# A change to a kernel

A Trainium2 kernel in raw Bass. Each change is traced through the code before it is run; then its result is given, and at the end why.

## The inputs

From the reference program:

~~~python
D_MODEL = 1024
BATCH = 1
SEQ = 1024
DEPTH = 2
CHUNK = 64
HEAD_DIM = 64
A_Q_HEADS = 8
A_KV_HEADS = 2
A_WINDOW = 128
A_WINDOW_CHUNKS = A_WINDOW // CHUNK
B_HEADS = 8
SB_BLOCK = 128
C_HEADS = 16
C_LEFT_CHUNKS = 8
C_REL_CLIP = 256
C_REL_SIZE = (CHUNK - 1) + C_REL_CLIP + 1
T5_BUCKETS = 32
T5_MAX_DIST = 128
N_GROUPS = 4
EXPERTS_PER_GROUP = 8
N_EXPERTS = N_GROUPS * EXPERTS_PER_GROUP
D_EXPERT = 512
MOE_TOP_K = 2
MOE_BLOCK = 128
DEEPNORM_ALPHA = (2 * DEPTH) ** 0.25
DEEPNORM_BETA = (8 * DEPTH) ** -0.25
LN_EPS = 1e-5
NEG_INF = -1e30
N_EVEN = (DEPTH + 1) // 2
N_ODD = DEPTH // 2
A_Q_W = A_Q_HEADS * HEAD_DIM
A_KV_W = A_KV_HEADS * HEAD_DIM
B_W = B_HEADS * HEAD_DIM
AB_SPLIT_SIZES = (A_Q_W, A_KV_W, A_KV_W, B_W, B_W, B_W)
AB_IN = sum(AB_SPLIT_SIZES)
AB_OUT = A_Q_W + B_W
C_W = C_HEADS * HEAD_DIM
kernel_name = "hybrid_swa_stickbreak_chunkattn_hmoe"
_drawn_inputs = setup_inputs
def setup_inputs(seed: int = 0) -> dict:
    key = jax.random.key(seed)
    ks = jax.random.split(key, 18)
    f32 = jnp.float32
    nrm = lambda k, shape, sc: jax.random.normal(k, shape, f32) * sc
    return {
        "x": nrm(ks[0], (BATCH, SEQ, D_MODEL), 1.0),
        "ab_w_in": nrm(ks[1], (N_EVEN, D_MODEL, AB_IN), D_MODEL ** -0.5),
        "ab_w_out": nrm(ks[2], (N_EVEN, AB_OUT, D_MODEL), AB_OUT ** -0.5 * DEEPNORM_BETA),
        "ab_sinks": nrm(ks[3], (N_EVEN, A_Q_HEADS), 0.5),
        "t5_bias": nrm(ks[4], (T5_BUCKETS, A_Q_HEADS), 0.5),
        "c_w_in": nrm(ks[5], (N_ODD, D_MODEL, 3 * C_W), D_MODEL ** -0.5),
        "c_w_out": nrm(ks[6], (N_ODD, C_W, D_MODEL), C_W ** -0.5 * DEEPNORM_BETA),
        "c_rel_bias": nrm(ks[7], (N_ODD, C_HEADS, C_REL_SIZE), 0.5),
        "ln_gain": 1.0 + nrm(ks[8], (DEPTH, 2, D_MODEL), 0.02),
        "ln_bias": nrm(ks[9], (DEPTH, 2, D_MODEL), 0.02),
        "moe_w_group": nrm(ks[10], (DEPTH, D_MODEL, N_GROUPS), D_MODEL ** -0.5),
        "moe_b_group": nrm(ks[11], (DEPTH, N_GROUPS), 0.01),
        "moe_w_router": nrm(ks[12], (DEPTH, N_GROUPS, D_MODEL, EXPERTS_PER_GROUP), D_MODEL ** -0.5),
        "moe_b_router": nrm(ks[13], (DEPTH, N_GROUPS, EXPERTS_PER_GROUP), 0.01),
        "moe_w_gate": nrm(ks[14], (DEPTH, N_EXPERTS, D_MODEL, D_EXPERT), D_MODEL ** -0.5),
        "moe_w_up": nrm(ks[15], (DEPTH, N_EXPERTS, D_MODEL, D_EXPERT), D_MODEL ** -0.5),
        "moe_w_down": nrm(ks[16], (DEPTH, N_EXPERTS, D_EXPERT, D_MODEL), D_EXPERT ** -0.5 * DEEPNORM_BETA),
    }
def setup_inputs(seed=0):
    import zlib
    import numpy as np
    out = dict(_drawn_inputs(seed))
    spreads = {}
    factors = {'ab_sinks': 25.416,
     'c_rel_bias': 2.957,
     'moe_b_group': 17.033,
     'moe_b_router': 7.258,
     't5_bias': 2.956}
    for name, (base, spread) in spreads.items():
        noise = np.random.default_rng([zlib.crc32(name.encode()), seed]).standard_normal(out[name].shape)
        drawn = base * np.exp(spread * noise) if base else spread * noise
        out[name] = jnp.asarray(drawn.astype(out[name].dtype))
    for name, factor in factors.items():
        out[name] = (out[name] * factor).astype(out[name].dtype)
    return out
~~~

## The kernel

This version passes the check below. Parts that the changes do not touch are left out, as marked.

~~~python
import math
from contextlib import ExitStack
import numpy as np
import concourse.bass as bass
import concourse.mybir as mybir
F32 = mybir.dt.float32
F32R = mybir.dt.float32r
BF16 = mybir.dt.bfloat16
I32 = mybir.dt.int32
ALU = mybir.AluOpType
ACT = mybir.ActivationFunctionType
AX = mybir.AxisListType
P = 128
SEQ = 1024
D = 1024
TILES = SEQ // P
CH = D // P
DH = 64
BANK = 512
CHUNK = 64
ALPHA = 4 ** 0.25
LN_EPS = 1e-5
NEG = -1e30
# ... lines 24 to 32 left out
SLOT_W = 4096
KB = 256
AT_X_HI, AT_X_LO, AT_ROWS, AT_WORK = 0, 32, 64, 96
# ... lines 36 to 51 left out
        self.kv, self.kv_from, self.spread = kv, kv_from, spread
# ... lines 53 to 58 left out
        self.m, self.pair = m, pair
# ... lines 60 to 65 left out
class Layer:
    def __init__(self, pairs, first, fills):
        self.pairs = pairs
        self.steps = TILES * len(pairs)
        self.jobs = [Job(m, pairs[n]) for m, n in first]
# ... lines 71 to 79 left out
        halves += [(i, g) for i in range(self.first, len(self.jobs)) for g in range(2)]
        self.nth = {half: n for n, half in enumerate(halves)}
        self.nth_split = {}
        for i, g in halves:
            if self.jobs[i].m != V:
# ... lines 85 to 87 left out
        for i, j in enumerate(self.jobs):
            so_far[self.slot[i]] += 16 * len(j.cols)
            self.landed.append(so_far[self.slot[i]])
        self.pieces = []
        for pair, jobs in zip(pairs, self.fills):
            todo = [(i, g, part) for i in jobs for g in range(2) for part in range(2)]
# ... lines 94 to 99 left out
        for s in range(self.steps):
            pair, t = self.at(s)
            own = {"low": count}
            if t == 0 and (V, pair.n) in self.index:
                own["values"] = count + 1
            if pair.blocks[t] > 4:
                own["high"] = count + 1
            count += len(own)
            self.group.append(own)
    def at(self, s):
        return self.pairs[s // TILES], s % TILES
    def groups_to(self, s):
        return max(self.group[s].values()) + 1
    def needed(self, n):
        return max(self.nth[self.index[Q, n], 1], self.nth[self.index[K, self.pairs[n].kv_from], 1]) + 1
    def before(self, n):
        same = [o.n for o in self.pairs[:n] if o.kv == self.pairs[n].kv]
# ... lines 117 to 137 left out
class Chain:
    def __init__(self, eng, sem, base=0):
        self.eng, self.sem, self.base, self.n = eng, sem, base, 0
    def link(self, ins):
        self.n += 1
        ins.then_inc(self.sem, 1)
        self.eng.wait_ge(self.sem, self.base + self.n)
def build(nc, x, ab_w_in, ab_w_out, ab_sinks, t5_bias, c_w_in, c_w_out, c_rel_bias, ln_gain, ln_bias,
          moe_w_group, moe_b_group, moe_w_router, moe_b_router, moe_w_gate, moe_w_up, moe_w_down, out):
    ctx = ExitStack()
    with ctx:
        def sb(name, shape, dt=F32):
            return ctx.enter_context(nc.sbuf_tensor(name, shape, dt))
        x1_dram = nc.dram_tensor("x1_rows", [SEQ, D], F32).ap()
        x2_dram = nc.dram_tensor("x2_rows", [SEQ, D], F32).ap()
# ... lines 153 to 160 left out
        psum = ctx.enter_context(nc.psum_tensor("psum", [P, 8 * BANK], F32))
        def bank(b, n=1):
            return psum[:, b * BANK:(b + n) * BANK]
# ... lines 164 to 168 left out
        plan = sb("plan", [P, EXTRA + 2], I32)
# ... lines 170 to 180 left out
        def place(kb, elements, dt=F32):
            names[0] += 1
            assert kb * 1024 + elements * (2 if dt == BF16 else 4) <= ARENA_KB * 1024
            return nc.alloc_sbuf_tensor_at(f"arena_{names[0]}", [P, elements], dt, offset=arena0 + int(kb * 1024))[:]
        class Pen:
            def __init__(self, kb):
                self.kb = kb
            def __call__(self, elements, dt=F32):
                a = place(self.kb, elements, dt)
                self.kb += (elements + 7) // 8 * 8 / KB
                return a
        x_hi = place(AT_X_HI, CH * SEQ, F32R).rearrange("p (c t) -> p c t", c=CH)
        x_lo = place(AT_X_LO, CH * SEQ, F32R).rearrange("p (c t) -> p c t", c=CH)
        rows_all = place(AT_ROWS, TILES * D).rearrange("p (t d) -> p t d", t=TILES)
        line_c = place(AT_WORK + 52, LINE_C)
        line_a = place(AT_WORK + 56, LINE_A)
# ... lines 197 to 201 left out
        def lasting_sems(*names):
            return [ctx.enter_context(nc.semaphore(n)) for n in names]
# ... lines 204 to 215 left out
        w_raw = [place(AT_WORK + 4 * m, CH * P) for m in range(3)]
# ... lines 217 to 221 left out
        def fetch_job(eng, layer, i):
            slot = LAYERS[layer].slot[i]
            for c0, w, at in LAYERS[layer].jobs[i].cols:
                eng.dma_start(raw_of(layer, i).rearrange("p (c n) -> p c n", c=CH)[:, :, at:at + w],
                             w_in_of[layer].rearrange("(p c) n -> p c n", c=CH)[:, :, c0:c0 + w]
                             ).then_inc(raw_in[slot], 16)
        first_w_hi = [place(AT_WORK + 89 + 8 * i, CH * P, F32R) for i in range(2)]
        first_w_lo = [place(AT_WORK + 93 + 8 * i, CH * P, F32R) for i in range(2)]
        first_raw = [place(kb, CH * P) for kb in (AT_WORK + 93, AT_WORK + 101, 8)]
        def raw_of(layer, i):
            return first_raw[i] if layer == 1 and i < 3 else w_raw[LAYERS[layer].slot[i]]
        y_chunks = [place(AT_ROWS + 4 * n, SEQ) for n in range(CH)]
        def y_of(layer, n):
            return w_raw[0] if layer == 0 and n == CH - 1 else y_chunks[n]
        out_slots = [place(AT_WORK + 89 + 4 * i, D) for i in range(4)] + w_raw[1:3]
# ... lines 237 to 239 left out
        def fetch_out(sp, layer, c):
            if layer == 0 and c < 4:
                for h in range(2):
                    r0 = c * DH + 256 * h
                    sp.dma_start(out_slots[c][DH * h:DH * (h + 1), :], w_out_of[0][r0:r0 + DH, :]
# ... lines 245 to 251 left out
        def split_hi(act, tile, src):
            return act.copy(tile, src)
        def split_lo(eng, tile, src, high):
            return eng.tensor_tensor(tile, src, high.bitcast(F32), ALU.subtract)
# ... lines 256 to 262 left out
        class Load:
            def __init__(self):
# ... lines 265 to 269 left out
                tab_in, line_ready, ident_ready, turned, hi_kept, lo_kept, sink_in = sems(
                    "tab_in", "line_ready", "ident_ready", "turned", "hi_kept", "lo_kept", "sink_in")
                self.sink_in = sink_in
                self.early = 0
# ... lines 274 to 306 left out
                def scalar(act, split_w, keep_half, first_split):
                    def keep_tile(t):
                        for g in (2 * t, 2 * t + 1):
                            act.wait_ge(turned, g + 1)
                            split_hi(act, cols_of(x_hi, g % 2, g // 2), by_chunk(g % 4)).then_inc(hi_kept, 1)
# ... lines 312 to 330 left out
                def vector(dve, split_w, keep_half):
                    def keep_tile(t):
                        for g in (2 * t, 2 * t + 1):
                            dve.wait_ge(hi_kept, g + 1)
                            split_lo(dve, cols_of(x_lo, g % 2, g // 2), by_chunk(g % 4),
# ... lines 336 to 375 left out
                    turn_tile(6)
                    first_halves(2)
                    turn_tile(7)
                    pe.wait_ge(lo_kept, 2 * TILES)
                self.half_ready = lambda pe: pe.wait_ge(lo_kept, TILES)
                self.sync, self.gpsimd, self.scalar, self.vector, self.tensor = sync, gpsimd, scalar, vector, tensor
        def attention(layer, lead):
            plan = LAYERS[layer]
            n_a = sum(pair.kind == "a" for pair in plan.pairs)
            n_soft = sum(pair.soft for pair in plan.pairs)
            has_b = n_soft < len(plan.pairs)
            soft_steps = n_soft * TILES
            width, ahead = (256, 1) if n_a else (640, 0)
            WK = AT_WORK
            w_hi = first_w_hi + [place(WK + 32, CH * P, F32R)]
            w_lo = first_w_lo + [place(WK + 40, CH * P, F32R)]
# ... lines 392 to 403 stand in the diff
                probs_t = [[pen(SEQ) for _ in range(2)] for _ in range(2)]
                left.append([pen(SEQ), place(AT_ROWS + 28, SEQ)])
                floor = place(WK + 8, SEQ)
                assert pen.kb <= WK + 89
                pen = Pen(WK + 60)
                biased = [pen(width + 8) for _ in range(2)]
                probs_a = [[pen(width + 8) for _ in range(2)] for _ in range(2)]
                assert pen.kb <= WK + 68
                pen = Pen(WK + 84.25)
                bias = [[pen(width) for _ in range(2)] for _ in range(2)]
                assert pen.kb <= WK + 89
            else:
# ... lines 416 to 419 left out
                assert pen.kb <= WK + 89
# ... lines 421 to 425 left out
            (hi_ready, lo_ready, proj_done, hi_kept, proj_kept, o_ready, y_kept, bias_ready, dve_seq, pool_seq,
             consts_ready, s_ready0, s_ready1, s_read0, s_read1, low_ready0, low_ready1, e_ready0, e_ready1,
             p_ready0, p_ready1, t_ready0, t_ready1, t_copied0, t_copied1, bias_in0,
             bias_in1) = sems(*[f"{s}_{layer}" for s in (
                 "hi_ready", "lo_ready", "proj_done", "hi_kept", "proj_kept", "o_ready", "y_kept", "bias_ready",
# ... lines 431 to 436 left out
            t_ready, t_copied = (t_ready0, t_ready1), (t_copied0, t_copied1)
            bias_in = (bias_in0, bias_in1)
            B_TURN, B_PROJ, B_OUT = 4, 6, 7
            def need(eng, sem, n):
                if n > 0:
                    eng.wait_ge(sem, n)
            def probs_of(s, h):
                pair, t = plan.at(s)
                if pair.soft:
                    return probs_a[s % 2][h][:, ahead:]
# ... lines 447 to 452 stand in the diff
                start = 2 * h * BANK + (0 if nk <= BANK else BANK - first)
                return start, [(a, first) for a in range(0, nk, first)]
            def score_cols(pair, t, h):
                start, _ = score_pieces(pair, t, h)
                return psum[:, start:start + pair.blocks[t] * P]
            def high(pair, t):
                return pair.blocks[t] > 4
            def job_bank(i, g):
                return bank(6 + plan.nth[i, g] % 2 if i < plan.first else B_PROJ)
            def half_cols(g):
                return slice(g * BANK, (g + 1) * BANK)
            block = open_block()
            @block.sync
            def _(sp):
                def fetch_bias(n):
                    pair = plan.pairs[n]
# ... lines 469 to 477 left out
                lead.sync(sp)
                fetch_bias(0)
                for n in range(len(plan.pairs)):
                    for at, i in enumerate(plan.fills[n]):
                        need(sp, lo_ready, (i if plan.slot[i - 1] == plan.slot[i] else 1) - lead.early)
                        fetch_job(sp, layer, i)
                        if at == 0 and n + 1 < n_soft:
                            fetch_bias(n + 1)
                sp.wait_ge(proj_done, 2 * len(plan.jobs))
# ... lines 487 to 489 left out
            def _(pe):
                def project(i, g, part):
                    steps = ((w_hi[w_slot(i)], x_hi), (w_hi[w_slot(i)], x_lo), (w_lo[w_slot(i)], x_hi))
                    for a in range(12 * part, 12 * part + 12):
                        k, c = a // CH, a % CH
                        if a == 0:
                            n = plan.nth[i, g]
                            need(pe, proj_kept, n - (1 if n <= 2 * plan.first else 0))
                            need(pe, hi_ready, i + 1 - lead.early)
                            if i == 0 and g == 0:
                                lead.half_ready(pe)
                        if k == 2 and c == 0:
                            need(pe, lo_ready, i + 1 - lead.early)
                        w, xs = steps[k]
                        mm = pe.matmul(job_bank(i, g), w[:, c * P:(c + 1) * P], xs[:, c, half_cols(g)],
                                       start=(a == 0), stop=(a == 23))
                    if part == 1:
                        mm.then_inc(proj_done, 1)
                def scores(s):
                    pair, t = plan.at(s)
                    if t == 0:
                        pe.wait_ge(proj_kept, plan.needed(pair.n))
                    for h in range(2):
                        need(pe, s_read[h], s)
                    b, kv, k0 = pair.n % 2, pair.kv, pair.key0(t)
# ... lines 515 to 526 stand in the diff
                    pair, t = plan.at(s)
                    g = 0 if what == "low" else 1
                    if what == "low":
                        pe.wait_ge(p_ready[h], s + 1)
                    need(pe, t_copied[h], plan.group[s][what])
                    for b in range(4 * g, min(pair.blocks[t], 4 * g + 4)):
                        mm = pe.transpose(bank(B_TURN + h)[:, (b - 4 * g) * P:(b - 4 * g + 1) * P],
                                          probs_of(s, h)[:, b * P:(b + 1) * P], ident[:])
                    mm.then_inc(t_ready[h], 1)
                def turn_values(s, h):
                    pair, _ = plan.at(s)
                    pe.wait_ge(proj_kept, 2 * plan.index[V, pair.n] + 2)
# ... lines 539 to 543 left out
                def apply(s):
                    pair, t = plan.at(s)
# ... lines 546 to 550 left out
                    for b in range(pair.blocks[t]):
                        for h in range(2):
                            mm = pe.matmul(bank(B_OUT)[DH * h:DH * (h + 1), (t % 4) * P:(t % 4 + 1) * P],
                                           v_r[pair.kv][:, (kt + b) * P + DH * h:(kt + b) * P + DH * (h + 1)],
# ... lines 555 to 557 left out
                lead.tensor(pe, project)
# ... lines 559 to 562 left out
                for s in range(plan.steps):
                    pair, t = plan.at(s)
# ... lines 565 to 585 left out
            def keep_turned(eng, copy, s, h, what):
                pair, t = plan.at(s)
# ... lines 588 to 590 left out
                copy(probs_t[s % 2][h][:, a:b], bank(B_TURN + h)[:, 0:b - a]).then_inc(t_copied[h], 1)
            def free_for(eng, i):
                job = plan.jobs[i]
                n = job.pair.n
                if job.m == Q:
                    for h in range(2):
                        need(eng, s_ready[h], TILES * (n - 1))
                elif job.m == K and plan.before(n) is not None:
# ... lines 599 to 601 left out
            def _(act):
                def split_w(i):
                    act.wait_ge(raw_in[plan.slot[i]], raw_before[layer][plan.slot[i]] + plan.landed[i])
                    if i >= plan.first:
                        act.wait_ge(proj_done, plan.nth[i - 2, 1] + 1)
                    act.copy(w_hi[w_slot(i)], raw_of(layer, i)).then_inc(hi_ready, 1)
                def keep_half(i, g):
                    job = plan.jobs[i]
                    b, kv = job.pair.n % 2, job.pair.kv
                    cols = half_cols(g)
                    if job.m != V:
# ... lines 613 to 621 stand in the diff
                    pair, _ = plan.at(s)
                    act.wait_ge(t_ready[h], plan.group[s]["values"] + 1)
                    if plan.before(pair.n) is not None:
                        act.wait_ge(o_ready, TILES * (plan.before(pair.n) + 1))
                    act.copy(v_r[pair.kv][:, half_cols(h)], bank(B_TURN + h)).then_inc(t_copied[h], 1)
                def soft(s, h):
                    pair, t = plan.at(s)
                    nk = pair.blocks[t] * P
                    act.wait_ge(low_ready[h] if pair.kind == "a" else s_read[h], s + 1)
                    if s >= 2:
# ... lines 632 to 635 left out
                def sigmoid(s, h):
                    pair, t = plan.at(s)
# ... lines 638 to 644 left out
                def begin(s):
                    for h in range(2):
                        if plan.at(s)[0].soft:
# ... lines 648 to 650 left out
                lead.scalar(act, split_w, keep_half, lambda: act.wait_ge(lo_ready, 3 - lead.early))
# ... lines 652 to 656 left out
                for s in range(plan.steps):
                    pair, t = plan.at(s)
# ... lines 659 to 662 left out
                    for h in range(2):
                        keep_turned(act, act.copy, s, h, "low")
# ... lines 665 to 667 left out
                    if high(pair, t) and not pair.soft:
                        for h in range(2):
                            keep_turned(act, act.copy, s, h, "high")
# ... lines 671 to 673 left out
            def _(dve):
                chain = Chain(dve, dve_seq)
                def split_w(i):
                    dve.wait_ge(hi_ready, i + 1 - lead.early)
                    split_lo(dve, w_lo[w_slot(i)], raw_of(layer, i), w_hi[w_slot(i)]).then_inc(lo_ready, 1)
                def keep_half(i, g):
                    job = plan.jobs[i]
                    b, kv = job.pair.n % 2, job.pair.kv
                    cols = half_cols(g)
                    if job.m == V:
                        dve.wait_ge(proj_done, plan.nth[i, g] + 1)
# ... lines 685 to 695 stand in the diff
                            for h in range(2):
                                dve.wait_ge(t_ready[h], plan.group[TILES * max(old)]["values"] + 1)
                        if job.pair.soft:
                            dve.tensor_copy(v_t[:, cols], job_bank(i, g)).then_inc(proj_kept, 1)
                        else:
                            value_steps(job.pair, job_bank(i, g), g)
                    if g == 1 and i != plan.first - 1 and plan.first <= i + 2 < len(plan.jobs):
                        split_w(i + 2)
                def value_steps(pair, values, g):
                    a, b = g * BANK, (g + 1) * BANK
                    if g == 0:
# ... lines 707 to 710 left out
                    dve.tensor_tensor(v_t[:, a:b], v_t[:, a:b], values, ALU.subtract).then_inc(proj_kept, 1)
                def lower(s, h):
                    pair, t = plan.at(s)
# ... lines 714 to 729 left out
                def scale(s):
                    pair, t = plan.at(s)
                    for h in range(2):
                        dve.wait_ge(e_ready[h], s + 1)
                        ins = dve.reciprocal(recip[s % 2][h], rowsum[s % 2][h])
                    chain.link(ins)
# ... lines 736 to 738 left out
                def product(s, h):
                    pair, t = plan.at(s)
# ... lines 741 to 748 left out
                    dve.tensor_tensor_scan(left[s % 2][h][:, SEQ - nk:SEQ][:, ::-1], keep[h][:, 0:nk][:, ::-1],
                                           floor[:, SEQ - nk:SEQ][:, ::-1], 1.0, ALU.mult, ALU.max
                                           ).then_inc(p_ready[h], 1)
                def keep_y(s):
                    pair, t = plan.at(s)
# ... lines 754 to 757 left out
                    else:
                        for i in range(4):
                            a = t - 3 + i
                            ins = dve.tensor_scalar(y[:, a * P:(a + 1) * P], bank(B_OUT)[:, i * P:(i + 1) * P],
                                                    last_values[b_of(pair)][:, a:a + 1], None, ALU.add)
                        ins.then_inc(y_kept, 1)
                def begin(s):
                    for h in range(2):
                        if plan.at(s)[0].soft:
# ... lines 767 to 769 left out
                lead.vector(dve, split_w, keep_half)
                if n_a:
                    dve.wait_ge(lead.sink_in, 16)
# ... lines 773 to 776 left out
                if plan.at(0)[0].soft:
                    scale(0)
                split_w(plan.first + 1)
                for s in range(plan.steps):
                    pair, t = plan.at(s)
# ... lines 782 to 785 left out
                    if s + 1 < plan.steps and plan.at(s + 1)[0].soft:
# ... lines 787 to 796 left out
            def _(pool):
                lead.gpsimd(pool)
                chain = Chain(pool, pool_seq)
                for n in range(n_soft):
                    pool.wait_ge(bias_in[n % 2], 32 * (n // 2 + 1))
                    first = CHUNK if n_a else 0
                    for h in range(2):
# ... lines 804 to 806 left out
                        ins = pool.memset(bias[n % 2][h][CHUNK:P, width - first - CHUNK:width], NEG)
                    ins.then_inc(bias_ready, 1)
                if has_b:
                    pool.wait_ge(lo_ready, 3)
                    pool.wait_ge(bias_ready, n_soft)
                    chain.link(pool.memset(floor, 0.0))
                    pool.affine_select(out=floor[:, SEQ - P:SEQ], in_=floor[:, SEQ - P:SEQ],
# ... lines 814 to 841 left out
        AT_W_HI, AT_W_LO = AT_WORK + 12, AT_WORK + 44
        class MixerOut:
            def __init__(self, layer, moe):
                self.layer, self.moe = layer, moe
                n = f"_m{layer}"
                w_hi = place(AT_W_HI, CH * D, F32R).rearrange("p (c n) -> p c n", c=CH)
                w_lo = place(AT_W_LO, CH * D, F32R).rearrange("p (c n) -> p c n", c=CH)
                x_t = place(AT_WORK, D)
                gain_bias = place(AT_WORK + 4, 2 * D).rearrange("p (k n) -> p k n", k=2)
# ... lines 851 to 863 left out
                T, G, E = TILES, GROUPS, EXPERTS
# ... lines 865 to 883 left out
                one = place(AT_CHOICE, ENTRIES * E, BF16).rearrange("p (f e) -> p f e", f=ENTRIES)
                rank = place(AT_CHOICE + 1, ENTRIES)
                count_row = place(AT_CHOICE + 1.25, E)
# ... lines 887 to 890 left out
                ended = place(44, EXTRA * E).rearrange("p (j e) -> p j e", j=EXTRA)
# ... lines 892 to 899 left out
                def sync(sp):
# ... lines 901 to 913 left out
                    for cols, src in ((gain_cols, ln_gain), (bias_cols, ln_bias)):
                        sp.dma_start(cols, src[layer, 0:1, :].rearrange("o (p c) -> (o p) c", c=CH)
# ... lines 916 to 923 left out
                    for k, src in enumerate((ln_gain, ln_bias)):
# ... lines 925 to 939 left out
                def tensor(pe):
# ... lines 941 to 959 left out
                    def ranks(g):
# ... lines 961 to 963 left out
                        for i, t in enumerate(ROUTE_GROUPS[g]):
                            cols = rank_bank(g)[:, i * E:(i + 1) * E]
                            mm = pe.matmul(cols, before_bf[:], chosen[:, t, :], start=True, stop=(t == 0))
                            if t > 0:
                                mm = pe.matmul(cols, ones_bf[:], so_far[:, t, :], start=False, stop=True)
# ... lines 969 to 976 left out
                    def product(t, half, c, k, **more):
                        ys, w = ((x_hi, w_hi), (x_lo, w_hi), (x_hi, w_lo))[k]
# ... lines 979 to 1050 left out
                def scalar(act, split_gate):
                    for c in range(CH):
                        split_hi(act, x_hi[:, c, :], y_of(layer, c)).then_inc(yh_kept, 1)
                        act.wait_ge(out_in[c], out_landed[layer][c])
                        split_hi(act, w_hi[:, c, :], out_slots[c]).then_inc(wh_ready, 1)
                    def keep_turned(t):
                        if t >= 1:
                            act.wait_ge(log_ready, t + 1)
                        for half in range(2):
                            act.wait_ge(x_turned, 2 * t + half + 1)
                            act.copy(x_t[:, half * BANK:(half + 1) * BANK], bank(B_TURN + half)).then_inc(x_kept, 1)
# ... lines 1062 to 1074 left out
                def vector(dve):
                    chain = Chain(dve, chain_sem)
                    L = chain.link
                    for c in range(CH):
                        dve.wait_ge(yh_kept, c + 1)
                        split_lo(dve, x_lo[:, c, :], y_of(layer, c), x_hi[:, c, :]).then_inc(yl_kept, 1)
                        dve.wait_ge(wh_ready, c + 1)
                        split_lo(dve, w_lo[:, c, :], out_slots[c], w_hi[:, c, :]).then_inc(wl_ready, 1)
# ... lines 1083 to 1125 left out
                    def choose(g, parts=(0, 1)):
# ... lines 1127 to 1144 left out
                        if 0 in parts:
# ... lines 1146 to 1152 left out
                            for i in range(nt):
                                ins = dve.tensor_tensor(se[:, i, :].rearrange("p (g e) -> p g e", g=G),
# ... lines 1155 to 1172 left out
                        ins = dve.tensor_tensor(chosen[:, ts, :], ones[0], ones[1], ALU.add)
                        for t in group[:-1]:
                            L(ins)
                            ins = dve.tensor_tensor(so_far[:, t + 1, :], so_far[:, t, :], chosen[:, t, :], ALU.add)
                        ins.then_inc(chosen_sent, 1)
                        dve.wait_ge(chosen_sent, g + 1)
                        t = group[-1]
                        ins = dve.tensor_tensor(so_far[:, t + 1, :], so_far[:, t, :], chosen[:, t, :], ALU.add)
                        if g == len(ROUTE_GROUPS) - 1:
                            ins.then_inc(chosen_sent, 1)
# ... lines 1183 to 1242 left out
                    dve.tensor_tensor(gap, m2, m1, ALU.subtract).then_inc(sent, 1)
# ... lines 1244 to 1316 left out
        class Moe:
            def __init__(self, layer):
# ... lines 1319 to 1326 left out
                self.sems = [nc.alloc_semaphore(s + self.n) for s in names]
# ... lines 1328 to 1337 left out
            def half_of(self, e, w, s):
                cols = slice(s * SLOT_W // 2, (s + 1) * SLOT_W // 2)
                return cols, self.src[w][bass.ds(e, 1), :, cols].rearrange("o p n -> (o p) n")
            def fetch_half(self, sp, e, w, s):
                cols, src = self.half_of(e, w, s)
                sp.dma_start(self.raw[w][:, cols], src).then_inc(self.raw_in[w][s], 16)
# ... lines 1344 to 1346 left out
            def run(self, before, combine):
# ... lines 1348 to 1358 left out
                hi_ready, lo_ready, used = (hi0, hi1, hi2), (lo0, lo1, lo2), (gate_done, up_done, down_done)
# ... lines 1360 to 1363 left out
                w_hi, w_lo = self.w_hi, self.w_lo
# ... lines 1365 to 1378 left out
                LAST = EXPERTS - 1
                picks, tail = combine.picks, (combine.tail_hi, combine.tail_lo)
                HALF = SLOT_W // 2
# ... lines 1382 to 1432 left out
                def _(sp):
                    before.sync(sp)
                    sp.wait_ge(lo_ready[GATE], 1 + 2)
                    sp.wait_ge(rows_in[0], 16)
                    self.fetch(sp, 1, GATE)
                    def refill(w, e):
                        for s in range(2):
                            sp.wait_ge(lo_ready[w], 1 + 2 * (e - 1) + s + 1)
# ... lines 1441 to 1450 left out
                    sp.wait_ge(lo_ready[GATE], 1 + 2 * EXPERTS)
                    combine.weights_ahead(sp)
                    sp.wait_ge(lo_ready[UP], 1 + 2 * EXPERTS)
# ... lines 1454 to 1465 left out
                    sp.wait_ge(lo_ready[DOWN], 1 + 2 * EXPERTS)
# ... lines 1467 to 1474 left out
                    def more(j):
# ... lines 1476 to 1478 left out
                        for w in range(3):
                            for s in range(2):
                                cols, src = self.half_of(e, w, s)
                                sp.dma_start(self.x_raw[w][:, cols], src).then_inc(x_raw, 16)
# ... lines 1483 to 1490 left out
                def _(pool):
                    def gather(b, token, sem):
                        pool.indirect_dma_start(out=rows[b], out_offset=None, in_=x1_dram,
                                                in_offset=bass.IndirectOffsetOnAxis(ap=token, axis=0),
                                                bounds_check=SEQ - 1, oob_is_err=False).then_inc(sem, 16)
# ... lines 1496 to 1513 left out
                    def clear_rows():
                        for b in range(2):
                            ins = pool.memset(rows[b], 0.0)
                        ins.then_inc(rows_ready, 1)
# ... lines 1518 to 1565 left out
                def _(pe):
# ... lines 1567 to 1570 left out
                    def gate(e, b, mid=None):
# ... lines 1572 to 1574 left out
                        def wait_lo():
                            if mid:
                                mid()
                            pe.wait_ge(lo_ready[GATE], 1 + 2 * (e + 1))
# ... lines 1579 to 1587 left out
                    def step(e, i, b, last):
# ... lines 1589 to 1593 left out
                        mm_in(pe, UP, b, B_UP, up_hi,
                              lambda: pe.wait_ge(lo_ready[UP], 1 + 2 * (e + 1))).then_inc(up_done, 1)
# ... lines 1596 to 1608 left out
                        mm_down(pe, down_hi, lambda: pe.wait_ge(lo_ready[DOWN], 1 + 2 * (e + 1)),
# ... lines 1610 to 1636 left out
                def _(act):
                    def split_half(w, e, s):
                        act.wait_ge(self.raw_in[w][s], 1 + 16 * (e + 1))
                        cols = slice(s * HALF, (s + 1) * HALF)
                        act.copy(w_hi[w][:, cols], self.raw[w][:, cols]).then_inc(hi_ready[w], 1)
# ... lines 1642 to 1651 left out
                    act.copy(c_hi[0], bank(B_XT, 2)).then_inc(xh_kept, 1)
                    act.wait_ge(xt_ready, 1 + 2)
                    act.copy(c_hi[1], bank(B_XT, 2)).then_inc(xh_kept, 1)
                    split(GATE, 1)
                    def step(e, i, b, last):
# ... lines 1657 to 1663 left out
                        if e > 0 and not last:
                            act.wait_ge(up_done, 1 + e)
                            act.wait_ge(xt_ready, 1 + e + 2)
                            act.copy(c_hi[1 - b], bank(B_XT, 2)).then_inc(xh_kept, 1)
# ... lines 1668 to 1673 left out
                        act.copy(h_hi, bank(B_HT)).then_inc(hh_kept, 1)
# ... lines 1675 to 1677 left out
                        if not last:
                            act.wait_ge(down_done, 1 + e + 1)
                            act.copy(res[b][:, 0:BANK], bank(B_Y)).then_inc(y_act, 1)
                            return
                        act.wait_ge(lo_ready[GATE], 1 + 2 * EXPERTS)
# ... lines 1683 to 1687 left out
                        for s in range(2):
                            act.wait_ge(down_done, ALL_DOWN - 1 + s)
                            act.mul(tail[0][:, s * BANK:(s + 1) * BANK], bank(B_Y + s), w_slot).then_inc(tail_hi, 1)
# ... lines 1691 to 1694 left out
                    def more(j):
                        for w in range(3):
# ... lines 1697 to 1699 left out
                            act.copy(w_hi[w], self.x_raw[w]).then_inc(x_hi_w, 1)
                        act.wait_ge(x_turn, 1 + j + 1)
                        act.copy(c_hi[0], bank(B_XT, 2)).then_inc(x_colh, 1)
# ... lines 1703 to 1705 left out
                        act.copy(h_hi, bank(B_HT)).then_inc(x_hth, 1)
# ... lines 1707 to 1717 left out
                def _(dve):
                    def split_half(w, e, s):
                        cols = slice(s * HALF, (s + 1) * HALF)
                        dve.wait_ge(hi_ready[w], 1 + 2 * e + s + 1)
                        split_lo(dve, w_lo[w][:, cols], self.raw[w][:, cols], w_hi[w][:, cols]
                                 ).then_inc(lo_ready[w], 1)
# ... lines 1724 to 1726 left out
                    def keep_cols(e, b):
                        dve.wait_ge(xh_kept, 1 + e + 1)
                        split_lo(dve, c_lo[b], bank(B_XT, 2), c_hi[b]).then_inc(xl_kept, 1)
# ... lines 1730 to 1738 left out
                    def step(e, i, b, last):
# ... lines 1740 to 1751 left out
                        split_lo(dve, h_lo, bank(B_HT), h_hi).then_inc(hl_kept, 1)
# ... lines 1753 to 1780 left out
                        for s in range(2):
                            cols = slice(s * BANK, (s + 1) * BANK)
                            dve.wait_ge(tail_hi, s + 1)
                            dve.scalar_tensor_tensor(out=tail[1][:, cols], in0=bank(B_Y + s), scalar=w_slot,
                                                     in1=tail[0][:, cols].bitcast(F32), op0=ALU.mult,
                                                     op1=ALU.subtract).then_inc(tail_lo, 1)
                        if not combine.last:
                            combine.make(dve, 0)
                    def place_weights():
                        pairs = slot_rows[:, LAST, 1:2]
# ... lines 1791 to 1805 left out
                    def more(j):
                        for w in range(3):
                            dve.wait_ge(x_hi_w, 1 + 3 * j + w + 1)
                            ins = split_lo(dve, w_lo[w], self.x_raw[w], w_hi[w])
                        ins.then_inc(x_w, 1)
                        dve.wait_ge(x_colh, 1 + j + 1)
                        split_lo(dve, c_lo[0], bank(B_XT, 2), c_hi[0]).then_inc(x_cols, 1)
# ... lines 1813 to 1815 left out
                        split_lo(dve, h_lo, bank(B_HT), h_hi).then_inc(x_htl, 1)
# ... lines 1817 to 1827 left out
        class Combine:
# ... lines 1829 to 1866 left out
            def split_early_hi(self, act, i):
                if not self.last:
                    act.wait_ge(raw_in[i], raw_before[1][i] + LAYERS[1].landed[i])
                    split_hi(act, first_w_hi[i], first_raw[i]).then_inc(early_hi, 1)
# ... lines 1871 to 1876 left out
            def scale_rows(self, act, t):
                self.rows_here(act, t)
                if t not in self.by_vector:
                    ins = self.scale(act, self.firsts, 0, t)
                if t >= MADE:
                    ins = self.scale(act, self.seconds, 1, t)
                ins.then_inc(scaled, 1)
# ... lines 1884 to 1907 left out
            def begin(self):
# ... lines 1909 to 1911 left out
                (summed, added, var_ready, root_ready, scale_ready, normed, gained, shifted, ended, turned,
                 hi_kept, lo_kept, out_done, chain_sem) = sems(*[s + n for s in (
# ... lines 1914 to 1940 left out
                def sum_up(pe, t):
# ... lines 1942 to 1948 left out
                    for s in range(2):
                        cols = slice(s * BANK, (s + 1) * BANK)
                        into = sum_banks(t)[:, cols]
# ... lines 1952 to 1962 left out
                def add(dve, chain, t):
# ... lines 1964 to 1969 left out
                    if t < MADE:
                        self.was_made(dve, t)
                        ins = dve.tensor_tensor(held(t), firsts[t], sum_banks(t), ALU.add)
                    else:
                        self.x1_here(dve, t)
                        ins = dve.scalar_tensor_tensor(out=held(t), in0=x1[t], scalar=ALPHA, in1=sum_banks(t),
                                                       op0=ALU.mult, op1=ALU.add)
                    ins.then_inc(added, 1)
# ... lines 1978 to 1992 left out
                def scalar(act, split_w=None, keep_half=None, first_split=None):
                    def keep_tile(t):
# ... lines 1995 to 1997 left out
                        for g in (2 * t, 2 * t + 1):
                            act.wait_ge(turned, g + 1)
                            split_hi(act, cols_of(x_hi, g % 2, g // 2), by_chunk(g % 2)).then_inc(hi_kept, 1)
# ... lines 2001 to 2018 left out
                def vector(dve, split_w=None, keep_half=None):
                    chain = Chain(dve, chain_sem)
                    def keep_tile(t):
                        for g in (2 * t, 2 * t + 1):
                            dve.wait_ge(hi_kept, g + 1)
# ... lines 2024 to 2100 left out
        lead = Load
        for layer in range(2):
# ... lines 2103 to 2105 left out
            lead = combine.begin
# ... lines 2107 to 2122 left out
~~~

## The check

Each version is built for the chip and then run in the instruction-level simulator with its race detector on. The run must end, and the outputs must be finite and agree with the reference within bounds. A version can fail by a data race, a semaphore race, a deadlock, NaN or inf, wrong values, a read of memory that it has not written, or a refusal by the build. The simulator fills memory that was never written with NaN and refuses most reads of bytes that still belong to an earlier tile. The race detector takes semaphore waits and drains, with what follows from them, as order. Queue order serves between TensorE's matmuls and transposes, except in the row-tile case below; on another engine it does not order a compute instruction's write after an earlier compute instruction's read, whatever the distance. It also counts as data races, when nothing orders them, two engines on one PSUM bank and 32-partition quadrant, reads included; two matmuls from different row tiles of one tiling mode into one bank and quadrant; and two Pool instructions in which different Q7 cores both read or both write the same 16 partitions, the cores being counted from each operand's start partition. A wait on an engine's compute instruction covers its earlier compute instructions. Most reads of SBUF or PSUM bytes last written under another tensor's name are refused, padding included.

## Change 1, to the kernel above

~~~diff
--- before.py
+++ after.py
@@ -392,12 +392,16 @@
             def w_slot(i):
                 return i if i < plan.first else i % 2
             pen = Pen(WK + 12)
-            q_hi, q_lo = [pen(SEQ, F32R) for _ in range(2)], [pen(SEQ, F32R) for _ in range(2)]
-            k_hi, k_lo = [pen(SEQ, F32R) for _ in range(2)], [pen(SEQ, F32R) for _ in range(2)]
+            q_two, k_two = [[[pen(SEQ, F32R) for _ in range(2)] for _ in range(2)] for _ in range(2)]
             v_r = [pen(SEQ) for _ in range(2)]
             assert pen.kb == WK + 52
             small = place(WK + 105, 64)
             v_t = place(WK + 4, SEQ)
+            q_homes = [place(AT_ROWS + 4 * n, SEQ, F32R) for n in range(8)]
+            if layer == 0:
+                q_homes[7] = place(WK, SEQ, F32R)
+            else:
+                q_homes[0] = place(WK + 8, SEQ, F32R)
             if has_b:
                 keep = [pen(SEQ) for _ in range(2)]
                 left = [[pen(SEQ) for _ in range(2)]]
@@ -447,6 +451,12 @@
                 return left[s % 2][h][:, SEQ - pair.blocks[t] * P:]
             def b_of(pair):
                 return pair.n % 2
+            def own(h):
+                return slice(DH * h, DH * (h + 1))
+            def other(h):
+                return own(1 - h)
+            def q_hi(n):
+                return q_homes[n]
             def score_pieces(pair, t, h):
                 nk = pair.blocks[t] * P
                 first = nk if nk <= BANK else nk // 2
@@ -515,12 +525,15 @@
                     places = [score_pieces(pair, t, h) for h in range(2)]
                     done = [None, None]
                     for a, w in places[0][1]:
-                        for k, (qs, ks) in enumerate(((q_hi, k_hi), (q_lo, k_hi), (q_hi, k_lo))):
-                            for h in range(2):
-                                own = slice(DH * h, DH * (h + 1))
-                                at = places[h][0] + a
-                                done[h] = pe.matmul(psum[:, at:at + w], qs[b][own, t * P:(t + 1) * P],
-                                                    ks[kv][own, k0 + a:k0 + a + w], start=(k == 0), stop=(k == 2))
+                        keys = slice(k0 + a, k0 + a + w)
+                        into = [psum[:, places[h][0] + a:places[h][0] + a + w] for h in range(2)]
+                        qs = slice(t * P, (t + 1) * P)
+                        for h in range(2):
+                            pe.matmul(into[h], q_hi(pair.n)[own(h), qs], k_two[kv][h][own(h), keys],
+                                      start=True, stop=False)
+                        for h in range(2):
+                            done[h] = pe.matmul(into[h], q_two[b][h][:, qs], k_two[kv][h][:, keys],
+                                                start=False, stop=True)
                     for h in range(2):
                         done[h].then_inc(s_ready[h], 1)
                 def turn(s, h, what):
@@ -613,9 +626,16 @@
                         act.wait_ge(proj_done, plan.nth[i, g] + 1)
                         free_for(act, i)
                     if job.m == Q:
-                        act.mul(q_hi[b][:, cols], job_bank(i, g), DH ** -0.5).then_inc(hi_kept, 1)
+                        if layer == 0 and job.pair.n == len(plan.pairs) - 1:
+                            act.wait_ge(lo_ready, len(plan.jobs) - lead.early)
+                        act.mul(q_hi(job.pair.n)[:, cols], job_bank(i, g), DH ** -0.5)
+                        for h in range(2):
+                            ins = act.mul(q_two[b][h][other(h), cols], job_bank(i, g)[own(h), :], DH ** -0.5)
+                        ins.then_inc(hi_kept, 1)
                     elif job.m == K:
-                        act.copy(k_hi[kv][:, cols], job_bank(i, g)).then_inc(hi_kept, 1)
+                        for h in range(2):
+                            ins = act.copy(k_two[kv][h][own(h), cols], job_bank(i, g)[own(h), :])
+                        ins.then_inc(hi_kept, 1)
                     if g == 1 and i != plan.first - 1 and plan.first <= i + 2 < len(plan.jobs):
                         split_w(i + 2)
                 def keep_values(s, h):
@@ -685,11 +705,17 @@
                     else:
                         dve.wait_ge(hi_kept, plan.nth_split[i, g] + 1)
                     if job.m == Q:
-                        dve.scalar_tensor_tensor(out=q_lo[b][:, cols], in0=job_bank(i, g), scalar=DH ** -0.5,
-                                                 in1=q_hi[b][:, cols].bitcast(F32), op0=ALU.mult, op1=ALU.subtract
-                                                 ).then_inc(proj_kept, 1)
+                        for h in range(2):
+                            ins = dve.scalar_tensor_tensor(out=q_two[b][h][own(h), cols], in0=job_bank(i, g)[own(h), :],
+                                                           scalar=DH ** -0.5,
+                                                           in1=q_hi(job.pair.n)[own(h), cols].bitcast(F32),
+                                                           op0=ALU.mult, op1=ALU.subtract)
+                        ins.then_inc(proj_kept, 1)
                     elif job.m == K:
-                        split_lo(dve, k_lo[kv][:, cols], job_bank(i, g), k_hi[kv][:, cols]).then_inc(proj_kept, 1)
+                        for h in range(2):
+                            ins = split_lo(dve, k_two[kv][h][other(h), cols], job_bank(i, g)[own(h), :],
+                                           k_two[kv][h][own(h), cols])
+                        ins.then_inc(proj_kept, 1)
                     else:
                         old = [n for m, n in plan.index if m == V and n < job.pair.n]
                         if old:
~~~

### Trace

1. Hunks in order.
 - Allocation: `q_hi`, `q_lo`, `k_hi`, `k_lo` (two F32R tiles each) become `q_two[2][2]` and `k_two[2][2]`. New `q_homes[8]` sits at AT_ROWS + 4n. Home 7 moves to WK in layer 0, home 0 to WK+8 in layer 1.
 - Helpers `own(h)`, `other(h)`, `q_hi(n)`.
 - `scores`: three 64-row products per head become one 64-row and one 128-row product, banks 0 to 3, signalling `s_ready`.
 - ACT `keep_half`: a new wait on `lo_ready`, a write of `q_hi(n)`, two half writes of `q_two`, two of `k_two`, one `hi_kept`.
 - DVE `keep_half`: remainders by halves, one `proj_kept`.

2. Space. Each comprehension takes 4 tiles of 4 KiB, so q and k take 16 each, v_r takes 8, and 12+16+16+8 = 52. `assert pen.kb == WK + 52` holds exactly. The homes use fixed places below ARENA_KB.

3. Is the algebra right? For h=0, rows 0-63 of `q_two[b][0]` are `own` and take the q remainder from DVE. Rows 64-127 are `other` and take ACT's rounded high part of head 0. `k_two[kv][0]` has k high in rows 0-63 and k low in rows 64-127. The 128-row product gives q_lo·k_hi + q_hi·k_lo, and the 64-row product gives q_hi·k_hi. For h=1 the halves swap on both sides alike. All three original terms are present, each once, with the same scale DH**-0.5.

4. Is any row of the full product unwritten? Per 512-column half, ACT writes `other(0)` and `other(1)` of q, and DVE writes `own(0)` and `own(1)`. For k the roles are reversed. All 128 rows are written before `proj_kept`, and `scores` at t=0 waits `plan.needed(pair.n)`.

5. PSUM flags and row tiles. With nk=128, head 0 uses bank 0 and head 1 uses bank 2. With nk=640, first=320, start is 192, and pieces are 192:512 and 512:832, one bank each. With nk=1024 the pieces are two whole banks. Each piece gets one start=True over M=128, then start=False. Nothing clears the bits in between. Do different row tiles meet in a bank? The 64-row tile of head 1 goes to banks 2 and 3, and head 0's to banks 0 and 1. The partner in each bank is a 128-row product, which is another tiling mode, so the race rule about one tiling mode is not met. Matmuls complete in program order, so the accumulation follows the start.

6. Operand legality. Both 64-row operands start at partition 64h. ACT reads PSUM at 0 or 64 and, for `q_two`, writes SBUF at the other; each operand carries its own start address, and both are quadrant boundaries. DVE has one PSUM and one SBUF tensor input, so neither the single-PSUM-input limit nor the two-SBUF-input quadrant hazard applies. F32R is read by DVE through bitcast, as `split_lo` does.

7. Ordering inside a projection. `hi_kept` sits on the last ACT instruction and covers the earlier ones. DVE waits `nth_split + 1`, so its PSUM reads do not meet ACT's on that bank. PE refills the bank after `proj_kept`. The count stays one per half.

8. Overwrite of `q_two`. For Q of pair 2, b=0, `free_for` waits `s_ready` at 8·(2-1)=8, so pair 0's eight score steps are over. For pair 7 it waits 48, the end of pair 5. DVE follows through `hi_kept`. The K path passes through the same `free_for` before both new writes; its body is partly left out.

9. `q_homes[n]` shares bytes with `y_chunks[n]`. Can y clobber q? `keep_y` of the b kind at t=3 writes tiles 0-3, columns 0:512. Those q columns were read by scores of t=0..3, which precede the applies on PE. Scores of t=4 and later read columns 512 on. At t=7 the rest is written after the last scores. DVE's own earlier read of `q_hi(n)` reaches PE by `proj_kept` and returns with `o_ready`. The wait and the soft branch are left out.

10. Home 7 in layer 0. `left[1][1]` owns AT_ROWS+28, so the home goes to WK, which is `w_raw[0]` and also `y_of(0, 7)`. `floor` (WK+8) and `v_t` (WK+4) lie on slots 2 and 1, so later fetches appear to use slot 0, and raw data must be finished with. `act.wait_ge(lo_ready, len(plan.jobs) - lead.early)` demands every split. DVE's split follows `hi_ready`, so ACT's copy and the DMA are covered too.

11. Can that wait be met? With L jobs, ACT issues `split_w(L-1)` at the end of `keep_half(L-3, 1)`. If the last pair's Q is job L-2 or L-1, that split is already issued when the wait is reached, and DVE's matching one depends only on job L-3. The wait then ends. If Q were L-3, ACT would wait for its own later instruction and hang. The order of jobs in `fills` is in lines 117 to 137, left out. `needed` takes a maximum over Q and K and fixes neither. This stays the chief open risk; no printed line shows the bad order.

12. Homes in layer 1. Home 0 is written during the lead, when AT_ROWS may still hold combine rows, and so lies at WK+8. In attention slot 2 is idle there: the first three jobs use `first_raw`, and `floor` exists only with `has_b`. The out weights reach WK+8 after `proj_done` at 2·len(jobs), past pair 0's scores in PE order. Home 1 at AT_ROWS+4 is written in pair 0, after the job's raw data, fetched after `lead.sync(sp)`. Whether the lead waits for its row stores, and what Combine keeps at WK+8, is left out.

13. Home 0 in layer 0 covers rows tile 0. The first half of Q0 needs `lead.half_ready`, which is `lo_kept` at TILES, so tiles 0-3 were turned and their rows already read by PE.

14. Weighing. Arithmetic, coverage of rows, PSUM flags and bank separation close on printed lines, and so does y aliasing but for the wait and the soft branch left out. Remaining are a hang if the last Q precedes the last two jobs, and second a race on a layer 1 home. The riskiest new access is the write to home 7 over `w_raw[0]`, closed for memory by the `lo_ready` wait. The targeted relocations fit the layout, so the forecast is a pass, with deadlock as the main alternative.

Verdict before the run: it passes the check (chance of passing: 66 in 100).

### Result

The version failed with a data race.

~~~text
RaceCondition: Single-core race (core 0)
WRITE(arena_31_79) without proper synchronization with prior op WRITE(arena_38_86) which is Activation instruction #18, but this WRITE is only synchronized with Activation instructions through #13.
Prior Instruction I-3045 : ACT TensorCopy out=[dt.float32r@arena_38_86_set+65536:[[1024, 64], [1, 512]]] in=[dt.float32@psum_set+265216:[[4096, 64], [1, 512]]]  update:S[hi_kept_0]++1
Current Instruction I-3051 : ACT TensorCopy wait:S[raw_2]>=16 out=[dt.float32r@arena_31_79_set:[[1024, 128], [1, 1024]]] in=[dt.float32@arena_8_56_set:[[1024, 128], [1, 1024]]]  update:S[hi_ready_0]++1
~~~

## Trying a fix

ACT instruction #18 copies 64 rows by 512 columns out of PSUM into partitions 64-127 of `arena_38_86`; I-3051 then writes all of `arena_31_79` from a raw weight tile. Taking `arena_31_79` as the third `w_hi`, at WK+32, and counting on through its `w_lo` and four `q_two`, `arena_38_86` is `k_two[0][1]`. The pen puts `k_two` at WK+28, 32, 36 and 40. Formerly WK+32 and WK+40 were `k_hi[1]` and `k_lo[1]`, needed only once kv=1 arrives. The new nesting gives WK+32 to kv=0, so `split_w(2)` would destroy its keys; a wait could not save them. The repair can return the third weight's bytes to kv=1. Drawing tiles half first restores that map; the same slip in `q_two` put b=0 on WK+16 instead of WK+20.

~~~diff
--- before.py
+++ after.py
@@ -393,5 +393,5 @@
                 return i if i < plan.first else i % 2
             pen = Pen(WK + 12)
-            q_two, k_two = [[[pen(SEQ, F32R) for _ in range(2)] for _ in range(2)] for _ in range(2)]
+            q_two, k_two = [list(zip(*[[pen(SEQ, F32R) for _ in range(2)] for _ in range(2)])) for _ in range(2)]
             v_r = [pen(SEQ) for _ in range(2)]
             assert pen.kb == WK + 52
~~~

For kv=0 the keys lie at WK+28 and WK+36, for kv=1 at WK+32 and WK+40, so the third weight again overlaps only kv=1, whose first write waits for a later projection. The total stays WK+52 and indexing is unchanged. ACT now writes WK+20 and WK+36 slightly before DVE formerly did, which a lead tile might contest. The larger risks were hidden by the early stop: the layer 1 homes and the `lo_ready` wait for the last Q. Chance of passing: 66 in 100.

The patched version passed the check.

The run confirms that drawing tiles half first frees kv=0's keys from the third weight; the patched version was not run on a chip. It cures the fault and gives up nothing of the change. The `q_two` half was not tested alone: no projection weight tile in the printed attention lines lies on WK+12 to 28, so no harm from the moved `q_two` offsets is shown. That a wait could not save the keys, and that kv=1 is first written only after a later projection, rests on the job order, which is left out. The third `w_hi` line was another place to mend.

## Why change 1 failed

The deciding rule is the checker's: two ACT writes to the same bytes need a semaphore wait or drain between them, and queue order does not serve. Before the change, kv 0's early keys shared no bytes with the third weight tile. A chip would be harmed too: the Trainium skill's PSUM page calls the ScalarE queue strict FIFO, and even in that order the weight copy replaces live keys.

The trace in hindsight. Step 2 stopped too early: "12+16+16+8 = 52. `assert pen.kb == WK + 52` holds exactly." The total is true, but the individual offsets were never set against the `w_hi` and `w_lo` lines, although `place(WK + 32, ...)` and `place(WK + 40, ...)` are printed in the kernel.

Step 4 held all 128 rows to be written before `proj_kept`, without asking who else writes those bytes. Step 8 checked reuse of `q_two` between pairs, and for the K path noted only that it goes through `free_for`; the weight tiles were not considered. Step 14 named home 7 as the riskiest new access, while the reordered key tiles were riskier. Its ground for forecasting a pass, "The targeted relocations fit the layout", failed for the regrouped tiles.

The deadlock feared in step 11 and the layer 1 home race kept open in step 12 concern lines that the patched version keeps. It passed the check, so neither occurs there in the simulator.

To carry over. When a change regroups tiles taken from a bump allocator, write out each new tile's offset and compare it with every fixed-offset tile in the same range and with when each is live; an unchanged total proves only that the end did not move.
